# A change to a kernel

A Trainium2 kernel in raw Bass. Each change is traced through the code before it is run; then its result is given, and at the end why.

## The inputs

From the reference program:

~~~python
D_MODEL = 2048
BATCH = 1
SEQ = 256
DEPTH = 1
DEC_BATCH = 1
DEC_SEQ = 64
PAST_LEN = 128
CHUNK = 64
N_PAST_CHUNKS = 8
A_REACH = N_PAST_CHUNKS * CHUNK
HEAD_DIM = 128
H_A = 8
H_B = 8
W_A = H_A * HEAD_DIM
W_B = H_B * HEAD_DIM
REL_CLIP = 128
N_REL = 2 * REL_CLIP + 1
D_FF = 4 * D_MODEL
D_PLE = 256
Q_BLOCK = 128
RMS_EPS = 1e-6
D_IN = 3 * W_A + 3 * W_B + H_B + 2 * D_MODEL
SPLITS = [int(s) for s in np.cumsum([W_A, W_A, W_A, W_B, W_B, W_B, H_B, D_MODEL])]
SCALE = HEAD_DIM ** -0.5
NEG = -1e30
kernel_name = 'hybrid_chunkband_fox_stream_step'
_drawn_inputs = setup_inputs
def setup_inputs(seed: int = 0) -> dict:
    key = jax.random.key(seed)
    ks = jax.random.split(key, 32)
    f32 = jnp.float32
    la = min(A_REACH, PAST_LEN)
    def nrm(k, shape, scale=1.0):
        return jax.random.normal(k, shape, f32) * scale
    def gain(k, shape):
        return 1.0 + 0.05 * jax.random.normal(k, shape, f32)
    return {
        'x_prompt': nrm(ks[0], (BATCH, SEQ, D_MODEL)),
        'x_sample': nrm(ks[1], (DEC_BATCH, DEC_SEQ, D_MODEL)),
        'p_prompt': nrm(ks[2], (DEPTH, BATCH, SEQ, D_PLE)),
        'p_sample': nrm(ks[3], (DEPTH, DEC_BATCH, DEC_SEQ, D_PLE)),
        'cache_a_k': nrm(ks[4], (DEPTH, DEC_BATCH, la, H_A, HEAD_DIM)),
        'cache_a_v': nrm(ks[5], (DEPTH, DEC_BATCH, la, H_A, HEAD_DIM)),
        'cache_b_k': nrm(ks[6], (DEPTH, DEC_BATCH, PAST_LEN, H_B, HEAD_DIM)),
        'cache_b_v': nrm(ks[7], (DEPTH, DEC_BATCH, PAST_LEN, H_B, HEAD_DIM)),
        'cache_b_logf': jax.nn.log_sigmoid(3.0 + nrm(ks[8], (DEPTH, DEC_BATCH, PAST_LEN, H_B))),
        'g_mix': gain(ks[9], (DEPTH, D_MODEL)),
        'w_in': nrm(ks[10], (DEPTH, D_MODEL, D_IN), D_MODEL ** -0.5),
        'b_f': 3.0 + 0.5 * jax.random.normal(ks[11], (DEPTH, H_B), f32),
        'rel_bias': nrm(ks[12], (DEPTH, H_A, N_REL), 0.1),
        'w_a_proj': nrm(ks[13], (DEPTH, W_A, D_MODEL), W_A ** -0.5),
        'w_b_proj': nrm(ks[14], (DEPTH, W_B, D_MODEL), W_B ** -0.5),
        'w_o': nrm(ks[15], (DEPTH, D_MODEL, D_MODEL), D_MODEL ** -0.5),
        'g_mlp': gain(ks[16], (DEPTH, D_MODEL)),
        'w_up': nrm(ks[17], (DEPTH, D_MODEL, D_FF), D_MODEL ** -0.5),
        'w_down': nrm(ks[18], (DEPTH, D_FF, D_MODEL), D_FF ** -0.5),
        'g_ple': gain(ks[19], (DEPTH, D_MODEL)),
        'w_ple_gate': nrm(ks[20], (DEPTH, D_MODEL, D_MODEL), D_MODEL ** -0.5),
        'w_ple_proj': nrm(ks[21], (DEPTH, D_PLE, D_MODEL), D_PLE ** -0.5),
        'g_final': gain(ks[22], (D_MODEL,)),
    }
def setup_inputs(seed=0):
    import zlib
    import numpy as np
    out = dict(_drawn_inputs(seed))
    spreads = {}
    factors = {'cache_b_logf': 20.643, 'rel_bias': 7.67, 'g_ple': 22.38}
    for name, (base, spread) in spreads.items():
        noise = np.random.default_rng([zlib.crc32(name.encode()), seed]).standard_normal(out[name].shape)
        drawn = base * np.exp(spread * noise) if base else spread * noise
        out[name] = __import__('jax').numpy.asarray(drawn.astype(out[name].dtype))
    for name, factor in factors.items():
        out[name] = (out[name] * factor).astype(out[name].dtype)
    return out
~~~

## The kernel

This version passes the check below. Parts that the changes do not touch are left out, as marked.

~~~python
import numpy as np
import concourse.bass as bass
from concourse import mybir
F32 = mybir.dt.float32
F32R = mybir.dt.float32r
ALU = mybir.AluOpType
ACT = mybir.ActivationFunctionType
AX_X = mybir.AxisListType.X
P = 128
D_MODEL = 2048
HEADS = 8
HD = 128
PAST = 128
NEW = 64
SEQ = 256
TOK = NEW + SEQ
KEYS = PAST + TOK
KB = D_MODEL // P
D_FF = 4 * D_MODEL
QUARTERS = D_FF // D_MODEL
D_PLE = 256
CHUNK = 64
SLAB_KB = 8
SLAB = SLAB_KB * P
SLOTS = 4
EPS = 1e-6
SCALE = HD ** -0.5
NEG = -1e30
REL_CLIP = 128
BIAS_ROW = 384
S0, S1 = 0, PAST + NEW
P0, P1, P2 = S1, S1 + P, S1 + P + SEQ
UNITS = 2 * HEADS
T_UNIT = 0
T_MERGE = T_UNIT + 3 * UNITS
T_OUT = T_MERGE + 3 * KB
T_FF = T_OUT + KB
T_PLE = T_FF + QUARTERS * 2 * KB
T_GATE = T_PLE + 2
T_END = T_GATE + KB
MIX, MLP, PLE, FINAL = range(4)
HEAD = 3
HEAD_SLABS = [2 * t for t in range(HEAD)] + [2 * t + 1 for t in range(HEAD)]
HEAD_BANKS = (2, 3, 0)
X_CHUNKS = ((0, 2), (2, 2), (4, 4), (8, 4), (12, 4))
WF_GROUPS = 4
WF_STEP = P // WF_GROUPS
LAST_TOK = TOK - 2 * P
Y_BLOCKS = 4
HALF_KB = KB // 2
Y_PIECES = ((0, 0), (0, 1), (1, 0), (1, 1), (2, 0), (2, 1), (0, 2), (0, 3), (1, 2), (1, 3))
Y_COLS = (0, D_MODEL, 2 * D_MODEL)
Y_BANKS = (0, 1, 6, 7, 4 + (T_GATE + KB - 1) % 2)
SUM_BANKS = (2, 3, 4 + T_GATE % 2)
class Panel:
    def __init__(self, first, stride=0, turn=0):
        self.first, self.stride, self.turn = first, stride, turn
        self.half = first % 2
    def plus(self, n):
        return Panel(self.first + n, self.stride, self.turn)
    def count(self, per=1, add=0):
        fixed = per * self.first + add
        return fixed + self.turn * (per * self.stride) if self.stride else fixed
    def loads(self):
        fixed = 16 * (self.first // 2 + 1)
        return fixed + self.turn * (8 * self.stride) if self.stride else fixed
class Unit:
    def __init__(self, head, mixer):
        self.head, self.mixer = head, mixer
    def count(self, per=1, add=0):
        return self.head * (2 * per) + (per * self.mixer + add)
def hybrid_layer(nc, io):
    from contextlib import ExitStack
    with ExitStack() as ctx:
        def sb(name, shape, dt=F32):
            return ctx.enter_context(nc.sbuf_tensor(name, shape, dt))
        def sem(name):
            return ctx.enter_context(nc.semaphore(name))
        def under(name, shape, dt=F32):
            guard = nc.sbuf_tensor(name, shape, dt)
            t = guard.__enter__()
            guard.__exit__(None, None, None)
            return t
        w_raw = sb("w_raw", [P, SLOTS, SLAB])
        w_hi = sb("w_hi", [P, SLOTS, SLAB], F32R)
        w_lo = sb("w_lo", [P, SLOTS, SLAB], F32R)
# ... lines 87 to 90 left out
        o_lo = sb("o_lo", [P, KB * TOK], F32R)
        y_rows = under("y_rows", [P, 2 * D_MODEL + D_MODEL // 2])
        m_hi = sb("m_hi", [P, KB * TOK], F32R)
        wf_raw = sb("wf_raw", [P, KB * HEADS])
        wf = sb("wf", [P, KB * HEADS])
        m_lo = sb("m_lo", [P, KB * TOK], F32R)
        gains = sb("gains", [P, 4 * KB])
        b_f = sb("b_f", [HEADS, 1])
        ident = sb("ident", [P, P])
        ones = sb("ones", [P, P])
        rstd = sb("rstd", [P, TOK])
        mean = sb("mean", [P, TOK])
        ssq = sb("ssq", [P, TOK])
        sq = sb("sq", [P, TOK])
        eps = sb("eps", [P, 1])
        neg_max = sb("neg_max", [P, 3])
        unused = sb("unused", [P, 1])
        exp_sum = sb("exp_sum", [P, 3])
        inv_sum = sb("inv_sum", [P, 3])
        f_query = sb("f_query", [P, 3])
        tmp = sb("tmp", [P, 6 * TOK])
        h = under("h", [P, KB * TOK])
        q_t = [sb(f"q_t{m}", [P, TOK]) for m in range(2)]
        k_t = [sb(f"k_t{m}", [P, KEYS]) for m in range(2)]
        v_t = [sb(f"v_t{m}", [P, NEW + TOK]) for m in range(2)]
        v_cache = [sb(f"v_cache{m}", [P, HD]) for m in range(2)]
        v_rows = sb("v_rows", [P, 3 * HD])
        bias = [sb(f"bias{m}", [P, P2]) for m in range(2)]
        f_keys = sb("f_keys", [P, KEYS])
        probs = sb("probs", [P, P2])
        probs_t = sb("probs_t", [P, 512])
        logf = sb("logf", [HEADS, KEYS])
        f_sum = f_keys
        banks = ctx.enter_context(nc.psum_tensor("banks", [P, 8, 512], F32))
        SCORES, SAMPLE, VALUES, TURNED = 4, 5, 6, 7
        SUMS = VALUES
        GATE_BANK = 4
        FORGET = SAMPLE
        o_acc = banks[:, VALUES, 0:TOK]
        bias_rows = nc.dram_tensor("bias_rows", [HEADS, P, 2 * P], F32).ap()
        f_rows = nc.dram_tensor("f_rows", [HEADS, KEYS], F32).ap()
        def blk(t, n, count=1):
            return t[:, bass.ds(n * TOK, count * TOK)]
        def tm(n, count=1):
            return tmp[:, n * TOK:(n + count) * TOK]
        def squares(c):
            return ple_part[:, c * 4 * TOK:(c + 1) * 4 * TOK]
        def gain(which, n):
            return gains[:, bass.ds(n + which * KB, 1)]
        def f32(ap):
            return ap.bitcast(F32)
        s_slab = [sem(f"slab_loaded{i}") for i in range(SLOTS)]
        s_whi = sem("slab_hi_ready")
        s_wlo = sem("slab_lo_ready")
        s_mul = sem("slab_multiplied")
        s_acc = sem("acc_read")
        s_x = [sem(f"x_chunk_loaded{i}") for i in range(len(X_CHUNKS))]
        s_first = sem("first_quarter_loaded")
        s_first_hi = sem("first_quarter_hi_ready")
        s_first_lo = sem("first_quarter_lo_ready")
        s_wf = sem("forget_weights_loaded")
        s_wf_g = sem("forget_weights_gained")
        s_fmul = sem("forget_parts_multiplied")
        s_fcopy = sem("forget_parts_copied")
        s_fadd = sem("forget_parts_added")
        s_facc = sem("forget_logits_read")
        s_small = sem("gains_loaded")
        s_forget = sem("forget_inputs_loaded")
        s_h = sem("h_loaded")
        s_const = sem("constants_ready")
        s_zero = sem("pads_zeroed")
        s_eps = sem("eps_ready")
        s_xhi = sem("x_hi_ready")
        s_xlo = sem("x_split")
# ... lines 165 to 215 left out
        def acc_count(t, add=1):
            return t.count(1, add - (2 if t.first >= T_GATE else 0))
        def token_half(t, half):
            return t[:, half * (TOK // 2):(half + 1) * (TOK // 2)]
        def tokens_of(t, rows, block=0):
            last = block * TOK + min(rows * P + P, TOK)
            return t[:, last - P:last]
        def y_piece(n, at_bank):
            rows, group = Y_PIECES[n]
            first = Y_COLS[rows] + group * Y_BLOCKS * P
            if at_bank:
                return banks[:, Y_BANKS[n % len(Y_BANKS)], 0:Y_BLOCKS * P]
            return y_rows[:, first:first + Y_BLOCKS * P]
        def by_engine(n, e):
            return (n + 1 - e) // 2
        def after(eng, s, value):
            if not isinstance(value, int) or value > 0:
                eng.wait_ge(s, value)
        def stand(eng, s, value):
            eng.wait_ge(s, value)
            eng.sem_inc(s_pass, 1)
        block = ctx.enter_context(nc.Block())
        @block.sync
        def _(sp):
            def load_x(c):
                first, blocks = X_CHUNKS[c]
                cols = slice(first * TOK, (first + blocks) * TOK)
                sp.dma_start(h[:, cols], io["x_t"][:, cols]).then_inc(s_x[c], 16)
            def load_slab(s, slot):
                sp.dma_start(w_raw[:, slot, :], s).then_inc(s_slab[slot], 16)
            w = io["w_slabs"]
            sp.dma_start(gains[:, :], io["gains"]).then_inc(s_small, 16)
            for c in range(3):
                load_x(c)
            load_slab(w[1], 1)
            load_slab(w[2], 2)
            for c in range(3, len(X_CHUNKS)):
                load_x(c)
            load_slab(w[3], 3)
            slabs = 2 * T_END
            first = SLOTS + (slabs - SLOTS) % SLOTS
            for s in range(SLOTS, first):
                sp.wait_ge(s_wlo, s - SLOTS + 1)
                load_slab(w[s], s % SLOTS)
            with sp.Fori(0, (slabs - first) // SLOTS) as i:
                for j in range(SLOTS):
                    s = first + j
                    split = sp.snap(i * SLOTS + (s - SLOTS + 1))
                    sp.wait_ge(s_wlo, split)
                    load_slab(w[bass.ds(i * SLOTS + s, 1)].rearrange("a p n -> (a p) n"), s % SLOTS)
            for pair in range(len(Y_PIECES) // 2):
                rows, group = Y_PIECES[2 * pair]
                cols = slice(group * Y_BLOCKS * P, (group + 2) * Y_BLOCKS * P)
                src = y_rows[:, Y_COLS[rows] + cols.start:Y_COLS[rows] + cols.stop]
                sp.wait_ge(s_scaled[0], pair + 1)
                sp.wait_ge(s_scaled[1], pair + 1)
                dst = io["y"][rows * P:rows * P + P, cols] if rows < 2 else io["y_last"]
                sp.dma_start(dst, src).then_inc(s_stored, 16)
            sp.wait_ge(s_stored, 16 * (len(Y_PIECES) // 2))
        @block.tensor
        def _(pe):
            def multiply(t, hi, lo, ready=None, value=None, bank_read=False, second=None, between=None, base=0):
                pe_bank = base + t.half
                if bank_read:
                    pe.wait_ge(s_acc, t.first - 1)
                for half in range(2):
                    if half and between:
                        between()
                    pe.wait_ge(s_wlo, t.count(2, half + 1))
                    slot = 2 * t.half + half
                    for kk in range(SLAB_KB):
                        k = half * SLAB_KB + kk
                        if k == KB - 1 and ready:
                            pe.wait_ge(ready, value)
                        bank = pe_bank if second is None or half == 0 else second
                        out = banks[:, bank, 0:TOK]
                        ws = slice(kk * P, (kk + 1) * P)
                        xs = slice(k * TOK, (k + 1) * TOK)
                        lo_k, hi_k = (0, KB - 1) if second is None else (half * SLAB_KB, half * SLAB_KB + SLAB_KB - 1)
                        nc.tensor.matmul(out, w_hi[:, slot, ws], hi[:, xs], start=k == lo_k, stop=False)
                        nc.tensor.matmul(out, w_hi[:, slot, ws], lo[:, xs], start=False, stop=False)
                        mm = nc.tensor.matmul(out, w_lo[:, slot, ws], hi[:, xs], start=False, stop=k == hi_k)
                    mm.then_inc(s_mul, 1)
            def token_sums(n, value):
                pe.wait_ge(s_ssq, value)
                nc.tensor.matmul(banks[:, SUMS, 0:TOK], ones[:, :], ssq[:, :], start=True, stop=True).then_inc(s_sum, 1)
            def scores(u):
                m = u.mixer
                q, k, v = q_t[m], k_t[m], v_t[m]
                pe.wait_ge(s_acc, u.count(3, T_UNIT + 3))
                pe.wait_ge(s_ld[m], u.head * 80 + 80)
                after(pe, s_logit, u.count(2))
                nc.tensor.matmul(banks[:, SCORES, 0:P], q[:, NEW:NEW + P], k[:, S1:S1 + P], start=True, stop=True)
                nc.tensor.matmul(banks[:, SCORES, P:P + SEQ], q[:, NEW + P:TOK], k[:, S1:KEYS], start=True, stop=True)
                nc.tensor.matmul(banks[:, SAMPLE, S0:S1], q[:, 0:P], k[:, 0:S1], start=True, stop=True).then_inc(s_score, 1)
            def turn(u, whole):
                pe.wait_ge(s_prob, u.count(3, 2 if whole else 1))
                after(pe, s_tcopy, u.count())
                b = banks[:, TURNED, 0:3 * P]
                tr = nc.tensor.transpose(b[:, 0:P], probs[:, P0:P1], ident[:, :])
                if whole:
                    nc.tensor.transpose(b[:, P:2 * P], probs[:, P1:P1 + P], ident[:, :])
                    tr = nc.tensor.transpose(b[:, 2 * P:3 * P], probs[:, P1 + P:P2], ident[:, :])
                tr.then_inc(s_turn, 1)
            def attend(u):
                pe.wait_ge(s_tcopy, u.count(1, 1))
                pe.wait_ge(s_sturned, u.count(1, 1))
                pe.wait_ge(s_vrows, u.count(1, 1))
                after(pe, s_olo, u.count())
                vc = v_cache[u.mixer]
                new, first, second = (v_rows[:, j * HD:(j + 1) * HD] for j in range(3))
                nc.tensor.matmul(o_acc[:, 0:NEW], vc[:, :], probs_t[:, 0:NEW], start=True, stop=False)
                nc.tensor.matmul(o_acc[:, 0:NEW], new, probs_t[:, NEW:P], start=False, stop=True)
                nc.tensor.matmul(o_acc[:, NEW:NEW + P], first, probs_t[:, P:2 * P], start=True, stop=True)
                nc.tensor.matmul(o_acc[:, NEW + P:TOK], first, probs_t[:, 2 * P:3 * P], start=True, stop=False)
                nc.tensor.matmul(o_acc[:, NEW + P:TOK], second, probs_t[:, 3 * P:4 * P], start=False, stop=True).then_inc(s_pv, 1)
            def mix_in(t, between=None, bank_read=False):
                multiply(t, x_hi, x_lo, between=between, bank_read=bank_read)
            def unit(t, earlier, before, whole=False):
                mix_in(t)
                if earlier:
                    attend(earlier)
                scores(before)
                mix_in(t.plus(1))
                mix_in(t.plus(2), between=lambda: turn(before, whole))
            def merge(t, first=False):
                multiply(t, o_hi, o_lo, s_olo if first else None, UNITS, second=2 + t.half)
            def head_step(t, k, slot):
                out = banks[:, HEAD_BANKS[t], 0:TOK]
                ws, xs = slice(k % SLAB_KB * P, (k % SLAB_KB + 1) * P), slice(k * TOK, (k + 1) * TOK)
                nc.tensor.matmul(out, w_hi[:, slot, ws], x_hi[:, xs], start=k == 0, stop=False)
                nc.tensor.matmul(out, w_hi[:, slot, ws], x_lo[:, xs], start=False, stop=False)
                return nc.tensor.matmul(out, w_lo[:, slot, ws], x_hi[:, xs], start=False, stop=k == KB - 1)
            def forget_parts():
                for first in range(0, KB, WF_GROUPS):
                    for g in range(WF_GROUPS):
                        k = first + g
                        out = banks[g * WF_STEP:g * WF_STEP + HEADS, FORGET, 0:TOK]
                        mm = nc.tensor.matmul(out, wf[:, k * HEADS:(k + 1) * HEADS], blk(h, k), start=first == 0, stop=first + WF_GROUPS == KB)
                mm.then_inc(s_fmul, 1)
            pe.wait_ge(s_idle, 1)
            for cols in (512,) * 13 + (256,) * 4:
                nc.tensor.matmul(banks[:, TURNED, 0:cols], blk(m_lo, 8, 2)[:, 0:P], blk(m_lo, 8, 2)[:, 0:cols], start=True, stop=True)
            for half in range(2):
                for t in range(HEAD):
                    s = half * HEAD + t
                    for k in range(half * SLAB_KB, (half + 1) * SLAB_KB):
                        if t == 0:
                            pe.wait_ge(s_xlo, k + 1)
                        if s == 0 and k == 0:
                            pe.wait_ge(s_first_lo, 1)
                        elif k % SLAB_KB == (SLAB_KB // 2 if s == 0 else 0):
                            pe.wait_ge(s_wlo, s + 1)
                        mm = head_step(t, k, s % SLOTS)
                    mm.then_inc(s_mul, 1)
                    if s == HEAD:
                        pe.wait_ge(s_wf_g, 1)
                        forget_parts()
            pe.wait_ge(s_const, 3)
            token_sums(0, 1)
            mix_in(Panel(T_UNIT + 3))
            pe.wait_ge(s_facc, 1)
            scores(Unit(0, 0))
            mix_in(Panel(T_UNIT + 4))
            mix_in(Panel(T_UNIT + 5))
            turn(Unit(0, 0), True)
# ... lines 382 to 390 left out
            def last_scores():
                attend(Unit(HEADS - 1, 0))
                scores(last)
# ... lines 394 to 406 left out
            with pe.Fori(0, KB // 2) as i:
                for j in range(2):
                    multiply(Panel(T_OUT + j, 2, i), m_hi, m_lo, None if j else s_mlo, KB)
            def up(t, first=False):
                multiply(t, x_hi, x_lo, s_xlo if first else None, 2 * KB)
            def down(t, quarter):
                multiply(t, o_hi, o_lo, None if t.half == (T_FF + 1) % 2 else s_olo, quarter * KB + 2 * KB)
# ... lines 414 to 445 left out
            def gate(t, between=None):
                multiply(t, x_hi, x_lo, between=between, base=GATE_BANK)
# ... lines 448 to 472 left out
            def keep_busy(count):
                for n in range(count):
                    nc.tensor.transpose(banks[:, Y_BANKS[-1], 0:P], ident[:, :], ident[:, :])
# ... lines 476 to 495 left out
        def _(act):
            def split_weights(t, halves=(0, 1)):
                for half in halves:
                    slot = 2 * t.half + half
                    act.wait_ge(s_slab[slot], t.loads())
                    after(act, s_mul, t.count(2, half - SLOTS + 1))
                    nc.scalar.activation(w_hi[:, slot, :], w_raw[:, slot, :], ACT.Copy).then_inc(s_whi, 1)
            def split_slab(s):
                act.wait_ge(s_slab[s % SLOTS], 16 * (s // SLOTS + 1))
                after(act, s_mul, s - SLOTS + 1)
                nc.scalar.activation(w_hi[:, s % SLOTS, :], w_raw[:, s % SLOTS, :], ACT.Copy).then_inc(s_whi, 1)
            def root(n):
                act.wait_ge(s_sum, n)
                nc.scalar.activation(mean[:, :], banks[:, SUMS, 0:TOK], ACT.Sqrt, bias=eps[:, :], scale=1.0 / D_MODEL).then_inc(s_root, 1)
            def ready_root():
                nc.scalar.activation(unused[:, :], ones[:, 0:1], ACT.Sqrt)
            def load_unit(u):
# ... lines 513 to 516 left out
                def head(t):
                    return t[bass.ds(i, 1)].rearrange("a p n -> (a p) n")
# ... lines 519 to 523 left out
                else:
                    after(act, s_bias[1], i * 3)
                    act.dma_start(f_keys[:, :], f_rows[bass.ds(i, 1), :].broadcast_to([P, KEYS])).then_inc(s_ld[1], 16)
                    act.dma_start(f_query[:, 1:3], bass.AP(tensor=f_rows.tensor, offset=i * KEYS + S1,
                                                           ap=[[1, P], [P, 2]]),
                                  allow_slow_non_contiguous=True).then_inc(s_ld[1], 16)
                    act.dma_start(f_query[0:NEW, 0:1], bass.AP(tensor=f_rows.tensor, offset=i * KEYS + PAST,
                                                               ap=[[1, NEW], [1, 1]]),
                                  allow_slow_non_contiguous=True).then_inc(s_ld[1], 16)
                act.dma_start(k_t[m][:, 0:PAST], head(io["k_cache_t"][m])).then_inc(s_ld[m], 16)
                act.dma_start(v_cache[m][:, :], head(io["v_cache"][m])).then_inc(s_ld[m], 16)
            def store_kv(u):
                m, i = u.mixer, u.head
                act.wait_ge(s_acc, u.count(3, T_UNIT + 3))
                for j, src in ((0, k_t[m][:, PAST:KEYS]), (1, v_t[m][:, NEW:NEW + TOK])):
                    out = io["kv_t"][2 * m + j][bass.ds(i, 1)].rearrange("a p n -> (a p) n")
                    act.dma_start(out, src).then_inc(s_kv[m], 16)
            def exps(u):
                after(act, s_inv, u.count())
                for n, (rows, c, a, b) in enumerate(((P, 1, P0, P1), (P, 2, P1, P2), (NEW, 0, S0, S1))):
                    act.wait_ge(s_max, u.count(3, n + 1))
                    nc.scalar.activation(probs[0:rows, a:b], probs[0:rows, a:b], ACT.Exp, bias=neg_max[0:rows, c:c + 1],
                                         accum_out=exp_sum[0:rows, c:c + 1]).then_inc(s_exp, 1)
            def copy_turned(u, whole=False):
                act.wait_ge(s_turn, u.count(1, 1))
                after(act, s_pv, u.count())
                cols = 3 * P if whole else P
                nc.scalar.activation(probs_t[:, P:P + cols], banks[:, TURNED, 0:cols], ACT.Copy).then_inc(s_tcopy, 1)
            def split_output(u):
                stand(act, s_pv, u.count(1, 1))
                nc.scalar.activation(blk(o_hi, u.head + HEADS * u.mixer), o_acc, ACT.Copy).then_inc(s_ohi, 1)
            quarter_cols = SLAB // 2
            act.dma_start(w_raw[:, 0, 0:quarter_cols], io["w_slabs"][0][:, 0:quarter_cols]).then_inc(s_first, 16)
            act.dma_start(w_raw[:, 0, quarter_cols:SLAB], io["w_slabs"][0][:, quarter_cols:SLAB]).then_inc(s_slab[0], 16)
            act.dma_start(wf_raw[:, :], io["w_forget"]).then_inc(s_wf, 16)
            act.dma_start(b_f[:, :], io["b_f"]).then_inc(s_forget, 16)
            act.dma_start(logf[:, 0:PAST], io["logf_cache_t"]).then_inc(s_forget, 16)
            act.wait_ge(s_const, 3)
            ready_root()
            act.wait_ge(s_small, 16)
            for c, (first, blocks) in enumerate(X_CHUNKS):
                act.wait_ge(s_x[c], 16)
                for n in range(first, first + blocks):
                    nc.scalar.activation(blk(x_hi, n), blk(h, n), ACT.Copy, scale=gain(MIX, n)).then_inc(s_xhi, 1)
                if c == 0:
                    act.wait_ge(s_first, 16)
                    nc.scalar.activation(w_hi[:, 0, 0:quarter_cols], w_raw[:, 0, 0:quarter_cols], ACT.Copy).then_inc(s_first_hi, 1)
                elif c == 1:
                    act.wait_ge(s_slab[0], 16)
                    nc.scalar.activation(w_hi[:, 0, quarter_cols:SLAB], w_raw[:, 0, quarter_cols:SLAB], ACT.Copy).then_inc(s_whi, 1)
                elif c == 2:
                    split_slab(1)
                    split_slab(2)
            split_slab(3)
            def square(c):
                nc.scalar.activation(squares(c), blk(h, 4 * c, 4), ACT.Square).then_inc(s_sqa, 1)
            square(0)
            square(1)
            split_slab(4)
            square(2)
            square(3)
            split_slab(5)
            rel = io["rel_rows"]
            act.dma_start(bias_rows, bass.AP(tensor=rel.tensor, offset=P - 1, ap=[[BIAS_ROW, HEADS], [-1, P], [1, 2 * P]])).then_inc(s_brow, 16)
            act.dma_start(io["rolled"][0], io["cache_a_k"][PAST - CHUNK:PAST, :]).then_inc(s_out, 16)
            act.dma_start(io["rolled"][1], io["cache_a_v"][PAST - CHUNK:PAST, :]).then_inc(s_out, 16)
            split_weights(Panel(3))
            act.wait_ge(s_fmul, 1)
            for g in range(1, WF_GROUPS):
                nc.scalar.activation(tm(2 + g)[0:HEADS], banks[g * WF_STEP:g * WF_STEP + HEADS, FORGET, 0:TOK], ACT.Copy).then_inc(s_fcopy, 1)
            root(1)
            act.wait_ge(s_xlo, KB)
            act.wait_ge(s_ssq, 1)
            act.wait_ge(s_brow, 16)
# ... lines 598 to 608 left out
            act.dma_start(f_rows, f_sum[0:HEADS, :]).then_inc(s_fst, 16)
            act.dma_start(io["logf_t"], logf[:, PAST:KEYS]).then_inc(s_out, 16)
            split_weights(Panel(7), (0,))
            copy_turned(Unit(0, 0), True)
# ... lines 613 to 615 left out
            def unit(t, earlier, before, this, whole=False):
                split_weights(t.plus(2))
                split_output(earlier)
                store_kv(before)
                exps(before)
                load_unit(this)
                split_weights(t.plus(3))
                split_weights(t.plus(4), (0,))
                copy_turned(before, whole)
                split_weights(t.plus(4), (1,))
# ... lines 626 to 633 left out
            def sigmoid(t, src, dst):
                act.wait_ge(s_acc, acc_count(t))
                nc.scalar.activation(tm(dst), tm(src), ACT.Sigmoid).then_inc(s_gate, 1)
            def merged(n):
                stand(act, s_merged, n + 1)
                nc.scalar.activation(blk(m_hi, n), tm(4), ACT.Copy).then_inc(s_mhi, 1)
            def merge(t, n):
                split_weights(t.plus(2))
                sigmoid(t, 0, 1)
                split_weights(t.plus(3))
                sigmoid(t.plus(1), 2, 3)
                split_weights(t.plus(4))
                merged(n)
# ... lines 647 to 670 left out
            def residual(t, n, which):
                stand(act, s_acc, acc_count(t))
                nc.scalar.activation(blk(x_hi, n), blk(h, n), ACT.Copy, scale=gain(which, n)).then_inc(s_xhi, 1)
# ... lines 674 to 678 left out
            def hidden(t, number, n):
                split_weights(t.plus(2))
                stand(act, s_sqr, number + 1)
                nc.scalar.activation(blk(o_hi, n), tm(1), ACT.Copy).then_inc(s_ohi, 1)
# ... lines 683 to 722 left out
            def gate(t, n, ahead):
                if ahead:
                    split_weights(t.plus(2))
                sigmoid(t, 0, 1)
                stand(act, s_sq, n + (2 * KB + 1))
                nc.scalar.activation(blk(h, n), blk(h, n), ACT.Copy, scale=gain(FINAL, n)).then_inc(s_hg, 1)
# ... lines 729 to 746 left out
        def _(dve):
            def split_weights(t, halves=(0, 1)):
                for half in halves:
                    slot = 2 * t.half + half
                    dve.wait_ge(s_whi, t.count(2, half + 1))
                    nc.vector.tensor_tensor(w_lo[:, slot, :], w_raw[:, slot, :], f32(w_hi[:, slot, :]), ALU.subtract).then_inc(s_wlo, 1)
            def summed(t, base=0):
                dve.wait_ge(s_mul, t.count(2, 2))
                return banks[:, base + t.half, 0:TOK]
            def inverse_rms(n):
                dve.wait_ge(s_root, n)
                nc.vector.reciprocal(rstd[:, :], mean[:, :]).then_inc(s_rstd, 1)
                dve.wait_ge(s_rstd, n)
            def split_input(n, which, number):
                dve.wait_ge(s_xhi, number + 1)
                nc.vector.scalar_tensor_tensor(out=blk(x_lo, n), in0=blk(h, n), scalar=gain(which, n), in1=f32(blk(x_hi, n)),
                                               op0=ALU.mult, op1=ALU.subtract).then_inc(s_xlo, 1)
# ... lines 764 to 786 left out
            def invert(u):
                dve.wait_ge(s_exp, u.count(3, 3))
                after(dve, s_prob, u.count(3))
                nc.vector.reciprocal(inv_sum[:, :], exp_sum[:, :]).then_inc(s_inv, 1)
            def split_output(u):
                dve.wait_ge(s_ohi, u.count(1, 1))
                n = u.head + HEADS * u.mixer
                nc.vector.tensor_tensor(blk(o_lo, n), o_acc, f32(blk(o_hi, n)), ALU.subtract).then_inc(s_olo, 1)
            def by_block(t, first, count, stride, at):
                return t[:, first:first + count * stride].rearrange("p (n c) -> p n c", n=count)[:, :, at:at + 32]
            def turn_values(u, rows=range(4)):
                if 0 in rows:
                    after(dve, s_pv, u.count())
                    dve.wait_ge(s_acc, u.count(3, T_UNIT + 3))
                for i in rows:
                    for j in range(4):
                        src = by_block(v_t[u.mixer][32 * i:32 * i + 32], 0, 3, P, 32 * j)
                        tr = nc.vector.transpose(by_block(v_rows[32 * j:32 * j + 32], 0, 3, P, 32 * i), src)
                if 3 in rows:
                    tr.then_inc(s_vrows, 1)
            def turn_second(u):
                dve.wait_ge(s_prob, u.count(3, 2))
                after(dve, s_pv, u.count())
                for i in range(4):
                    for j in range(4):
                        src = by_block(probs[32 * i:32 * i + 32], P1, 2, P, 32 * j)
                        nc.vector.transpose(by_block(probs_t[32 * j:32 * j + 32], 2 * P, 2, P, 32 * i), src)
            def turn_sample(u):
                dve.wait_ge(s_prob, u.count(3, 3))
                after(dve, s_pv, u.count())
                for i in range(NEW // 32):
                    for j in range(4):
                        src = by_block(probs[32 * i:32 * i + 32, 32 * j:32 * j + P], 0, 2, NEW, 0)
                        tr = nc.vector.transpose(by_block(probs_t[32 * j:32 * j + 32], 0, 2, NEW, 32 * i), src)
                tr.then_inc(s_sturned, 1)
            def split_slab(s):
                dve.wait_ge(s_whi, s + 1)
                nc.vector.tensor_tensor(w_lo[:, s % SLOTS, :], w_raw[:, s % SLOTS, :], f32(w_hi[:, s % SLOTS, :]), ALU.subtract).then_inc(s_wlo, 1)
            nc.vector.memset(f32(blk(m_lo, 8, 2)[:, 0:512]), 0.0).then_inc(s_idle, 1)
            nc.vector.memset(exp_sum[:, :], 1.0).then_inc(s_zero, 1)
            nc.vector.memset(eps[:, :], EPS).then_inc(s_eps, 1)
            dve.wait_ge(s_small, 16)
            quarter_cols = SLAB // 2
            for c, (first, blocks) in enumerate(X_CHUNKS):
                for n in range(first, first + blocks):
                    split_input(n, MIX, n)
                if c == 0:
                    dve.wait_ge(s_first_hi, 1)
                    nc.vector.tensor_tensor(w_lo[:, 0, 0:quarter_cols], w_raw[:, 0, 0:quarter_cols], f32(w_hi[:, 0, 0:quarter_cols]),
                                            ALU.subtract).then_inc(s_first_lo, 1)
                elif c == 1:
                    dve.wait_ge(s_whi, 1)
                    nc.vector.tensor_tensor(w_lo[:, 0, quarter_cols:SLAB], w_raw[:, 0, quarter_cols:SLAB], f32(w_hi[:, 0, quarter_cols:SLAB]),
                                            ALU.subtract).then_inc(s_wlo, 1)
                elif c == 2:
                    split_slab(1)
                    split_slab(2)
            split_slab(3)
            dve.wait_ge(s_wf, 16)
            nc.vector.tensor_tensor(wf[:, :].rearrange("p (k c) -> p k c", c=HEADS), wf_raw[:, :].rearrange("p (k c) -> p k c", c=HEADS),
                                    gains[:, MIX * KB:(MIX + 1) * KB].unsqueeze(2).broadcast_to([P, KB, HEADS]), ALU.mult).then_inc(s_wf_g, 1)
            dve.wait_ge(s_sqa, 2)
            nc.vector.tensor_tensor(squares(0), squares(0), squares(1), ALU.add).then_inc(s_sqd, 1)
            split_slab(4)
            dve.wait_ge(s_sqa, 4)
            nc.vector.tensor_tensor(squares(2), squares(2), squares(3), ALU.add).then_inc(s_sqd, 1)
            dve.wait_ge(s_sqd, 2)
            nc.vector.tensor_tensor(squares(0), squares(0), squares(2), ALU.add).then_inc(s_sqd, 1)
# ... lines 855 to 861 left out
            def head_sum(t):
                dve.wait_ge(s_mul, HEAD + t + 1)
                return banks[:, HEAD_BANKS[t], 0:TOK]
            lf = [tm(n)[0:HEADS] for n in range(6)]
# ... lines 866 to 868 left out
            nc.vector.tensor_tensor(lf[0], lf[1], rstd[0:HEADS, :], ALU.mult).then_inc(s_facc, 1)
            dve.wait_ge(s_xlo, KB)
            dve.wait_ge(s_ssq, 1)
            dve.wait_ge(s_fmul, 1)
# ... lines 873 to 878 left out
            def step(ins, n):
                ins.then_inc(s_fdve, 1)
                dve.wait_ge(s_fdve, n)
# ... lines 882 to 937 left out
            def gate_logits(t, dst, base=0):
                nc.vector.tensor_tensor(tm(dst), summed(t, base), rstd[:, :], ALU.mult).then_inc(s_acc, 1)
            def merge(t, n):
                acc = summed(t)
                dve.wait_ge(s_gate, n * 2 + 2)
                nc.vector.tensor_tensor(tm(4), acc, tm(1), ALU.mult).then_inc(s_branch, 1)
                nc.vector.tensor_tensor(tm(5), banks[:, 2 + t.half, 0:TOK], tm(3), ALU.mult).then_inc(s_acc, 1)
                dve.wait_ge(s_branch, n + 1)
                dve.wait_ge(s_acc, acc_count(t))
                nc.vector.tensor_tensor(tm(4), tm(4), tm(5), ALU.add).then_inc(s_merged, 1)
                dve.wait_ge(s_mhi, n + 1)
                nc.vector.tensor_tensor(blk(m_lo, n), tm(4), f32(blk(m_hi, n)), ALU.subtract).then_inc(s_mlo, 1)
            def merge_all(t, n):
                gate_logits(t, 0)
                split_weights(t.plus(2))
                gate_logits(t.plus(1), 2)
                split_weights(t.plus(3))
                merge(t.plus(2), n)
                split_weights(t.plus(4))
# ... lines 957 to 976 left out
            def add_to_h(t, n):
                nc.vector.tensor_tensor(blk(h, n), summed(t), blk(h, n), ALU.add).then_inc(s_acc, 1)
# ... lines 979 to 985 left out
            def hidden(t, number, n):
                acc = summed(t)
                nc.vector.scalar_tensor_tensor(out=tm(0), in0=acc, scalar=0.0, in1=rstd[:, :],
                                               op0=ALU.max, op1=ALU.mult).then_inc(s_acc, 1)
                dve.wait_ge(s_ohi, number + (UNITS + 1))
                nc.vector.tensor_tensor(blk(o_lo, n), tm(1), f32(blk(o_hi, n)), ALU.subtract).then_inc(s_olo, 1)
# ... lines 992 to 1034 left out
            def gate(t, n, ahead):
                gate_logits(t, 0, GATE_BANK)
                if ahead:
                    split_weights(t.plus(2))
                dve.wait_ge(s_gate, n + (2 * KB + 1))
                nc.vector.tensor_tensor(tm(2), tm(1), blk(ple_part, n), ALU.mult).then_inc(s_plep, 1)
                dve.wait_ge(s_plep, n + 1)
                nc.vector.tensor_tensor(blk(h, n), blk(h, n), tm(2), ALU.add).then_inc(s_hfin, 1)
# ... lines 1043 to 1091 left out
            def normalise(u):
                stand(pool, s_inv, u.count(1, 1))
                for rows, c, a, e in ((P, 1, P0, P1), (P, 2, P1, P2), (NEW, 0, S0, S1)):
                    nc.gpsimd.tensor_scalar(probs[0:rows, a:e], probs[0:rows, a:e], inv_sum[0:rows, c:c + 1], None, ALU.mult).then_inc(s_prob, 1)
# ... lines 1096 to 1109 left out
            def add_squares(done, ready, value, blocks=KB):
                pool.wait_ge(s_sum, done + 1)
                nc.gpsimd.memset(ssq[:, :], 0.0).then_inc(s_sqp, 1)
                pool.wait_ge(s_sqp, cleared[done])
                with pool.Fori(0, blocks) as n:
                    stand(pool, s_ssq, n + (done * KB + 1))
                    stand(pool, ready, n + value)
                    nc.gpsimd.tensor_tensor(sq[:, :], blk(h, n), blk(h, n), ALU.mult).then_inc(s_sq, 1)
                    pool.wait_ge(s_sq, n + (done * KB + 1))
                    nc.gpsimd.tensor_tensor(ssq[:, :], ssq[:, :], sq[:, :], ALU.add).then_inc(s_ssq, 1)
# ... lines 1120 to 1134 left out
def slabs_of(w):
    rows, cols = w.shape
    s = w.reshape(rows // SLAB, SLAB_KB, P, cols // P, P).transpose(3, 0, 2, 1, 4)
    return s.reshape(cols // P, rows // SLAB, P, SLAB)
def kernel(**inputs):
# ... lines 1140 to 1146 left out
    def put(first, panels):
        slabs[2 * first:2 * first + 2 * len(panels)] = panels.reshape(-1, P, SLAB)
# ... lines 1149 to 1161 left out
    put(T_PLE, proj.reshape(2, 2, P, SLAB))
    put(T_GATE, slabs_of(a["w_ple_gate"][0]))
    slabs[0:2 * HEAD] = slabs[HEAD_SLABS]
    def by_block(sample, prompt):
        t = np.concatenate([sample.reshape(NEW, -1), prompt.reshape(SEQ, -1)], 0)
        return np.ascontiguousarray(t.T.reshape(-1, P, TOK).transpose(1, 0, 2).reshape(P, -1))
    gains = np.stack([a["g_mix"][0], a["g_mlp"][0], a["g_ple"][0], a["g_final"]], 0)
    table = a["rel_bias"][0][:, ::-1]
    rel = np.concatenate([np.repeat(table[:, 0:1], REL_CLIP - 1, 1), table], 1)[:, 0:BIAS_ROW]
    arrays = {
        "w_slabs": slabs,
        "w_forget": np.ascontiguousarray(w_forget),
        "x_t": by_block(a["x_sample"], a["x_prompt"]),
        "p_t": by_block(a["p_sample"], a["p_prompt"]),
        "gains": np.ascontiguousarray(gains.reshape(4, KB, P).transpose(2, 0, 1).reshape(P, 4 * KB)),
        "b_f": np.ascontiguousarray(a["b_f"].reshape(HEADS, 1)),
        "rel_rows": np.ascontiguousarray(rel),
        "logf_cache_t": np.ascontiguousarray(a["cache_b_logf"][0, 0].T),
        "k_cache_t": np.ascontiguousarray(np.stack([a["cache_a_k"][0, 0], a["cache_b_k"][0, 0]]).transpose(0, 2, 3, 1)),
        "v_cache": np.ascontiguousarray(np.stack([a["cache_a_v"][0, 0], a["cache_b_v"][0, 0]]).transpose(0, 2, 1, 3)),
        "cache_a_k": np.ascontiguousarray(a["cache_a_k"].reshape(PAST, wa)),
# ... lines 1183 to 1192 left out
    io = {n: nc.dram_tensor("in_" + n, v.shape, F32, kind="ExternalInput").ap() for n, v in arrays.items()}
    io |= {n: nc.dram_tensor("out_" + n, s, F32, kind="ExternalOutput").ap() for n, s in outputs.items()}
# ... lines 1195 to 1201 left out
    def prompt(t):
        return np.ascontiguousarray(t[NEW:])[None, None]
    def sample(t):
        return np.ascontiguousarray(t[0:NEW])[None, None]
    def band(j):
        return np.concatenate([rolled[j], kv[j][0:NEW]], 0)[None, None]
# ... lines 1208 to 1211 left out
~~~

## The check

Each version is built for the chip and then run in the instruction-level simulator with its race detector on. The run must end, and the outputs must be finite and agree with the reference within bounds. A version can fail by a data race, a semaphore race, a deadlock, NaN or inf, wrong values, a read of memory that it has not written, or a refusal by the build. The simulator fills memory that was never written with NaN and refuses most reads of bytes that still belong to an earlier tile.

## Change 1, to the kernel above

~~~diff
--- before.py
+++ after.py
@@ -42,7 +42,9 @@
 HEAD = 3
 HEAD_SLABS = [2 * t for t in range(HEAD)] + [2 * t + 1 for t in range(HEAD)]
 HEAD_BANKS = (2, 3, 0)
-X_CHUNKS = ((0, 2), (2, 2), (4, 4), (8, 4), (12, 4))
+X_CHUNKS = ((0, 1), (1, 1), (2, 2), (4, 4), (8, 4), (12, 4))
+HALF_BLOCKS = SLAB_KB // 2
+HALF_SLAB = SLAB // 2
 WF_GROUPS = 4
 WF_STEP = P // WF_GROUPS
 LAST_TOK = TOK - 2 * P
@@ -94,7 +96,6 @@
         wf_raw = sb("wf_raw", [P, KB * HEADS])
         wf = sb("wf", [P, KB * HEADS])
         m_lo = sb("m_lo", [P, KB * TOK], F32R)
-        gains = sb("gains", [P, 4 * KB])
         b_f = sb("b_f", [HEADS, 1])
         ident = sb("ident", [P, P])
         ones = sb("ones", [P, P])
@@ -109,6 +110,8 @@
         inv_sum = sb("inv_sum", [P, 3])
         f_query = sb("f_query", [P, 3])
         tmp = sb("tmp", [P, 6 * TOK])
+        gains_x = under("gains_x", [P, 4 * KB + TOK])
+        gains = sb("gains", [P, 4 * KB])
         h = under("h", [P, KB * TOK])
         q_t = [sb(f"q_t{m}", [P, TOK]) for m in range(2)]
         k_t = [sb(f"k_t{m}", [P, KEYS]) for m in range(2)]
@@ -145,16 +148,15 @@
         s_mul = sem("slab_multiplied")
         s_acc = sem("acc_read")
         s_x = [sem(f"x_chunk_loaded{i}") for i in range(len(X_CHUNKS))]
-        s_first = sem("first_quarter_loaded")
-        s_first_hi = sem("first_quarter_hi_ready")
-        s_first_lo = sem("first_quarter_lo_ready")
+        s_half = [sem(f"first_half_slab_loaded{i}") for i in range(HEAD)]
+        s_half_hi = sem("first_half_slab_hi_ready")
+        s_half_lo = sem("first_half_slab_lo_ready")
         s_wf = sem("forget_weights_loaded")
         s_wf_g = sem("forget_weights_gained")
         s_fmul = sem("forget_parts_multiplied")
         s_fcopy = sem("forget_parts_copied")
         s_fadd = sem("forget_parts_added")
         s_facc = sem("forget_logits_read")
-        s_small = sem("gains_loaded")
         s_forget = sem("forget_inputs_loaded")
         s_h = sem("h_loaded")
         s_const = sem("constants_ready")
@@ -244,14 +246,16 @@
             def load_slab(s, slot):
                 sp.dma_start(w_raw[:, slot, :], s).then_inc(s_slab[slot], 16)
             w = io["w_slabs"]
-            sp.dma_start(gains[:, :], io["gains"]).then_inc(s_small, 16)
-            for c in range(3):
+            sp.dma_start(gains_x[:, :], io["gains_x"]).then_inc(s_x[0], 16)
+            for c in range(1, 4):
                 load_x(c)
-            load_slab(w[1], 1)
-            load_slab(w[2], 2)
-            for c in range(3, len(X_CHUNKS)):
-                load_x(c)
+            for s in range(HEAD):
+                sp.dma_start(w_raw[:, s, HALF_SLAB:SLAB], w[s][:, HALF_SLAB:SLAB]).then_inc(s_slab[s], 16)
+            load_x(4)
             load_slab(w[3], 3)
+            load_x(5)
+            sp.dma_start(b_f[:, :], io["b_f"]).then_inc(s_forget, 16)
+            sp.dma_start(logf[:, 0:PAST], io["logf_cache_t"]).then_inc(s_forget, 16)
             slabs = 2 * T_END
             first = SLOTS + (slabs - SLOTS) % SLOTS
             for s in range(SLOTS, first):
@@ -326,8 +330,7 @@
                 new, first, second = (v_rows[:, j * HD:(j + 1) * HD] for j in range(3))
                 nc.tensor.matmul(o_acc[:, 0:NEW], vc[:, :], probs_t[:, 0:NEW], start=True, stop=False)
                 nc.tensor.matmul(o_acc[:, 0:NEW], new, probs_t[:, NEW:P], start=False, stop=True)
-                nc.tensor.matmul(o_acc[:, NEW:NEW + P], first, probs_t[:, P:2 * P], start=True, stop=True)
-                nc.tensor.matmul(o_acc[:, NEW + P:TOK], first, probs_t[:, 2 * P:3 * P], start=True, stop=False)
+                nc.tensor.matmul(o_acc[:, NEW:TOK], first, probs_t[:, P:3 * P], start=True, stop=False)
                 nc.tensor.matmul(o_acc[:, NEW + P:TOK], second, probs_t[:, 3 * P:4 * P], start=False, stop=True).then_inc(s_pv, 1)
             def mix_in(t, between=None, bank_read=False):
                 multiply(t, x_hi, x_lo, between=between, bank_read=bank_read)
@@ -354,25 +357,35 @@
                         mm = nc.tensor.matmul(out, wf[:, k * HEADS:(k + 1) * HEADS], blk(h, k), start=first == 0, stop=first + WF_GROUPS == KB)
                 mm.then_inc(s_fmul, 1)
             pe.wait_ge(s_idle, 1)
-            for cols in (512,) * 13 + (256,) * 4:
+            for cols in (512,) * 10 + (256,) * 2:
                 nc.tensor.matmul(banks[:, TURNED, 0:cols], blk(m_lo, 8, 2)[:, 0:P], blk(m_lo, 8, 2)[:, 0:cols], start=True, stop=True)
-            for half in range(2):
+            for first in range(0, SLAB_KB, HALF_BLOCKS):
                 for t in range(HEAD):
-                    s = half * HEAD + t
-                    for k in range(half * SLAB_KB, (half + 1) * SLAB_KB):
+                    for k in range(first, first + HALF_BLOCKS):
                         if t == 0:
                             pe.wait_ge(s_xlo, k + 1)
-                        if s == 0 and k == 0:
-                            pe.wait_ge(s_first_lo, 1)
-                        elif k % SLAB_KB == (SLAB_KB // 2 if s == 0 else 0):
-                            pe.wait_ge(s_wlo, s + 1)
-                        mm = head_step(t, k, s % SLOTS)
-                    mm.then_inc(s_mul, 1)
-                    if s == HEAD:
-                        pe.wait_ge(s_wf_g, 1)
-                        forget_parts()
-            pe.wait_ge(s_const, 3)
-            token_sums(0, 1)
+                        if k == 0:
+                            pe.wait_ge(s_half_lo, t + 1)
+                        elif k == HALF_BLOCKS:
+                            pe.wait_ge(s_wlo, t + 1)
+                        mm = head_step(t, k, t)
+                    if first:
+                        mm.then_inc(s_mul, 1)
+            pe.wait_ge(s_wf_g, 1)
+            pe.wait_ge(s_x[len(X_CHUNKS) - 1], 16)
+            forget_parts()
+            for t in range(HEAD):
+                s = HEAD + t
+                for k in range(SLAB_KB, KB):
+                    if t == 0:
+                        pe.wait_ge(s_xlo, k + 1)
+                    if k == SLAB_KB:
+                        pe.wait_ge(s_wlo, s + 1)
+                    if t == HEAD - 1 and k == SLAB_KB + HALF_BLOCKS:
+                        pe.wait_ge(s_const, 3)
+                        token_sums(0, 1)
+                    mm = head_step(t, k, s % SLOTS)
+                mm.then_inc(s_mul, 1)
             mix_in(Panel(T_UNIT + 3))
             pe.wait_ge(s_facc, 1)
             scores(Unit(0, 0))
@@ -552,29 +565,32 @@
             def split_output(u):
                 stand(act, s_pv, u.count(1, 1))
                 nc.scalar.activation(blk(o_hi, u.head + HEADS * u.mixer), o_acc, ACT.Copy).then_inc(s_ohi, 1)
-            quarter_cols = SLAB // 2
-            act.dma_start(w_raw[:, 0, 0:quarter_cols], io["w_slabs"][0][:, 0:quarter_cols]).then_inc(s_first, 16)
-            act.dma_start(w_raw[:, 0, quarter_cols:SLAB], io["w_slabs"][0][:, quarter_cols:SLAB]).then_inc(s_slab[0], 16)
+            for s in range(HEAD):
+                act.dma_start(w_raw[:, s, 0:HALF_SLAB], io["w_slabs"][s][:, 0:HALF_SLAB]).then_inc(s_half[s], 16)
             act.dma_start(wf_raw[:, :], io["w_forget"]).then_inc(s_wf, 16)
-            act.dma_start(b_f[:, :], io["b_f"]).then_inc(s_forget, 16)
-            act.dma_start(logf[:, 0:PAST], io["logf_cache_t"]).then_inc(s_forget, 16)
             act.wait_ge(s_const, 3)
             ready_root()
-            act.wait_ge(s_small, 16)
-            for c, (first, blocks) in enumerate(X_CHUNKS):
+            def split_x(c):
+                first, blocks = X_CHUNKS[c]
                 act.wait_ge(s_x[c], 16)
                 for n in range(first, first + blocks):
                     nc.scalar.activation(blk(x_hi, n), blk(h, n), ACT.Copy, scale=gain(MIX, n)).then_inc(s_xhi, 1)
-                if c == 0:
-                    act.wait_ge(s_first, 16)
-                    nc.scalar.activation(w_hi[:, 0, 0:quarter_cols], w_raw[:, 0, 0:quarter_cols], ACT.Copy).then_inc(s_first_hi, 1)
-                elif c == 1:
-                    act.wait_ge(s_slab[0], 16)
-                    nc.scalar.activation(w_hi[:, 0, quarter_cols:SLAB], w_raw[:, 0, quarter_cols:SLAB], ACT.Copy).then_inc(s_whi, 1)
-                elif c == 2:
-                    split_slab(1)
-                    split_slab(2)
+            def split_first_half(s):
+                act.wait_ge(s_half[s], 16)
+                nc.scalar.activation(w_hi[:, s, 0:HALF_SLAB], w_raw[:, s, 0:HALF_SLAB], ACT.Copy).then_inc(s_half_hi, 1)
+            split_first_half(0)
+            split_x(0)
+            split_x(1)
+            split_x(2)
+            split_first_half(1)
+            split_first_half(2)
+            split_x(3)
+            for s in range(HEAD):
+                act.wait_ge(s_slab[s], 16)
+                nc.scalar.activation(w_hi[:, s, HALF_SLAB:SLAB], w_raw[:, s, HALF_SLAB:SLAB], ACT.Copy).then_inc(s_whi, 1)
+            split_x(4)
             split_slab(3)
+            split_x(5)
             def square(c):
                 nc.scalar.activation(squares(c), blk(h, 4 * c, 4), ACT.Square).then_inc(s_sqa, 1)
             square(0)
@@ -825,23 +841,29 @@
             nc.vector.memset(f32(blk(m_lo, 8, 2)[:, 0:512]), 0.0).then_inc(s_idle, 1)
             nc.vector.memset(exp_sum[:, :], 1.0).then_inc(s_zero, 1)
             nc.vector.memset(eps[:, :], EPS).then_inc(s_eps, 1)
-            dve.wait_ge(s_small, 16)
-            quarter_cols = SLAB // 2
-            for c, (first, blocks) in enumerate(X_CHUNKS):
+            def split_x(c):
+                first, blocks = X_CHUNKS[c]
                 for n in range(first, first + blocks):
                     split_input(n, MIX, n)
-                if c == 0:
-                    dve.wait_ge(s_first_hi, 1)
-                    nc.vector.tensor_tensor(w_lo[:, 0, 0:quarter_cols], w_raw[:, 0, 0:quarter_cols], f32(w_hi[:, 0, 0:quarter_cols]),
-                                            ALU.subtract).then_inc(s_first_lo, 1)
-                elif c == 1:
-                    dve.wait_ge(s_whi, 1)
-                    nc.vector.tensor_tensor(w_lo[:, 0, quarter_cols:SLAB], w_raw[:, 0, quarter_cols:SLAB], f32(w_hi[:, 0, quarter_cols:SLAB]),
-                                            ALU.subtract).then_inc(s_wlo, 1)
-                elif c == 2:
-                    split_slab(1)
-                    split_slab(2)
+            def split_first_half(s):
+                dve.wait_ge(s_half_hi, s + 1)
+                nc.vector.tensor_tensor(w_lo[:, s, 0:HALF_SLAB], w_raw[:, s, 0:HALF_SLAB], f32(w_hi[:, s, 0:HALF_SLAB]),
+                                        ALU.subtract).then_inc(s_half_lo, 1)
+            split_first_half(0)
+            dve.wait_ge(s_x[0], 16)
+            split_x(0)
+            split_x(1)
+            split_x(2)
+            split_first_half(1)
+            split_first_half(2)
+            split_x(3)
+            for s in range(HEAD):
+                dve.wait_ge(s_whi, s + 1)
+                nc.vector.tensor_tensor(w_lo[:, s, HALF_SLAB:SLAB], w_raw[:, s, HALF_SLAB:SLAB], f32(w_hi[:, s, HALF_SLAB:SLAB]),
+                                        ALU.subtract).then_inc(s_wlo, 1)
+            split_x(4)
             split_slab(3)
+            split_x(5)
             dve.wait_ge(s_wf, 16)
             nc.vector.tensor_tensor(wf[:, :].rearrange("p (k c) -> p k c", c=HEADS), wf_raw[:, :].rearrange("p (k c) -> p k c", c=HEADS),
                                     gains[:, MIX * KB:(MIX + 1) * KB].unsqueeze(2).broadcast_to([P, KB, HEADS]), ALU.mult).then_inc(s_wf_g, 1)
@@ -1165,15 +1187,16 @@
     def by_block(sample, prompt):
         t = np.concatenate([sample.reshape(NEW, -1), prompt.reshape(SEQ, -1)], 0)
         return np.ascontiguousarray(t.T.reshape(-1, P, TOK).transpose(1, 0, 2).reshape(P, -1))
+    x_t = by_block(a["x_sample"], a["x_prompt"])
     gains = np.stack([a["g_mix"][0], a["g_mlp"][0], a["g_ple"][0], a["g_final"]], 0)
     table = a["rel_bias"][0][:, ::-1]
     rel = np.concatenate([np.repeat(table[:, 0:1], REL_CLIP - 1, 1), table], 1)[:, 0:BIAS_ROW]
     arrays = {
         "w_slabs": slabs,
         "w_forget": np.ascontiguousarray(w_forget),
-        "x_t": by_block(a["x_sample"], a["x_prompt"]),
+        "x_t": x_t,
         "p_t": by_block(a["p_sample"], a["p_prompt"]),
-        "gains": np.ascontiguousarray(gains.reshape(4, KB, P).transpose(2, 0, 1).reshape(P, 4 * KB)),
+        "gains_x": np.ascontiguousarray(np.concatenate([gains.reshape(4, KB, P).transpose(2, 0, 1).reshape(P, 4 * KB), x_t[:, 0:TOK]], 1)),
         "b_f": np.ascontiguousarray(a["b_f"].reshape(HEADS, 1)),
         "rel_rows": np.ascontiguousarray(rel),
         "logf_cache_t": np.ascontiguousarray(a["cache_b_logf"][0, 0].T),
~~~

### Trace

1. The hunks, in order.
- `X_CHUNKS` becomes six chunks. `HALF_BLOCKS` = 4, `HALF_SLAB` = 512.
- `gains` moves to just before `h`, behind a new `gains_x = under(..., [P, 4*KB + TOK])`, [128, 384].
- `s_first*` become `s_half[0..2]`, `s_half_hi`, `s_half_lo`. `s_small` is removed.
- Sync: one DMA into `gains_x` on `s_x[0]`; second halves of slabs 0..2 on `s_slab[s]`; the `b_f` and `logf` loads move here.
- `attend`: two matmuls into bank 6 become one over `o_acc[:, NEW:TOK]`.
- Tensor head: fewer warm-ups, a new loop order, earlier `forget_parts` and `token_sums(0, 1)`.
- Scalar and Vector: reordered splits of x and of half slabs.
- Host: `gains_x` is the gains followed by `x_t[:, 0:TOK]`.

2. Layout of `gains_x`. `under` enters and exits the guard, so later allocations start at its address. `gains` is 64 floats, 256 bytes, and `h` follows. `gains_x` covers 1536 bytes: 256 of `gains`, then 1280 bytes, block 0 of `h`. The host array has the same order. The tensors after `h = under` (`q_t[0]`, ...) begin at the start of `h` as before. Total space is unchanged, since `gains` only moved.

Who writes `gains` and `blk(h, 0)` under those names before the first read? No instruction does: `load_x` now starts at chunk 1, and both are written through the name `gains_x`. The bytes are the intended ones if no padding falls between `gains` and `h`. 256 bytes is a multiple of 32 and of 64; the Trainium skill does not say how the allocator aligns. On timing, Scalar reads after `act.wait_ge(s_x[0], 16)` in `split_x(0)`, Vector after `dve.wait_ge(s_x[0], 16)`. What stays open is whether the simulator counts these bytes as belonging to an earlier tile. `gains_x` is released before `gains` and `h` exist, and is the writer here. This is the exposed point of the change.

3. `s_small`. The printed uses (sync DMA, act wait, dve wait) all go. The diff shows no other hunk, and any remaining use in the left-out lines cannot be seen. Later reads of `gains` on Vector (the `wf` product, `split_input`) and Scalar (`residual`, `gate`) stand behind each engine's own `s_x[0]` wait.

4. Slab semaphores. Slots 0..2 each receive 16 on `s_slab[s]` from the second-half DMA, slot 3 from `load_slab(w[3], 3)`. Slab 4 in slot 0: `split_slab(4)` waits `16 * (4 // 4 + 1)` = 32, the same as before. Each in-flight DMA has its own semaphore (`s_half[s]` against `s_slab[s]`). `s_whi` counts 1, 2, 3 for second halves, 4 for slab 3. `s_wlo` counts likewise.

Can the sync reload overwrite a first half still being read? Slab 4 waits `s_wlo >= 1`, the second-half subtract of slot 0. The first-half subtract of slot 0 is an earlier Vector instruction. The Trainium skill, "PSUM — Partial Sum Buffer", gives the Vector queue as strict FIFO, which is issue order. A chain is also available: Vector's `split_input` waits on `s_xhi`, but that covers Scalar only. Scalar's first-half read is closed by `dve.wait_ge(s_half_hi, s + 1)`, which precedes the `s_wlo` increment. Vector's own first-half read is separated from that increment by eight `split_input` instructions for slot 0 and at least four for slots 1 and 2, all issued in between on the same datapath. A detector that does not carry earlier same-engine reads along would flag it; the risk is small.

5. Tensor head, trip `first = 0`. t = 0: k = 0..3 waits `s_xlo` 1..4 and `s_half_lo >= 1`; it reads columns 0:512 of slot 0. t = 1 and 2 wait `s_half_lo` 2 and 3. No increment. Trip `first = 4`: t = 0 waits `s_xlo` 5..8; each t waits `s_wlo >= t + 1` for columns 512:1024 and then raises `s_mul` to t + 1. `split_slab(4)` waits `s_mul >= 1` before rewriting `w_hi` slot 0. The Trainium skill, "TensorE: Matmul & The Clock Gate", says matmuls start and end in program order, so that increment covers the earlier slot-0 reads too. The groups use banks 2, 3, 0, with `start=k == 0` once each, so no group clears another's bits.

Second loop: s = 3, 4, 5 use slots 3, 0, 1 after `s_wlo` 4, 5, 6, and raise `s_mul` to 4, 5, 6, matching `head_sum`'s `HEAD + t + 1`.

6. Deadlock at the start? Scalar: half 0, x blocks 0..3, halves 1 and 2, blocks 4..7, second halves, blocks 8..11, slab 3, blocks 12..15. Every wait there is a DMA without a preceding wait (`after(act, s_mul, 0)` is skipped for slab 3). Vector follows the same order and waits only on Scalar. `s_xhi` and `s_xlo` still count blocks 0..15 in order.

7. `forget_parts` reads all 16 blocks of `h`. Blocks 0..7 are covered through `s_xlo >= 8`, blocks 12..15 by `s_x[5]`. Blocks 8..11 (`s_x[4]`)? `s_wf_g` is raised by Vector after `split_x(5)`, whose waits on `s_xhi` follow Scalar's `s_x[4]` wait, so `pe.wait_ge(s_wf_g, 1)` closes it. `s_wf_g` needs nothing from Tensor.

8. `token_sums(0, 1)` at t = 2, k = 12 waits `s_ssq >= 1`. Tensor has then raised `s_mul` to 5. The squares need `s_sqa` 4, behind `split_slab(4)` (`s_mul >= 1`). The producer of `s_ssq` 1 is not printed; Vector lines 855 to 861 are left out. `head_sum`, which would need `s_mul >= 6`, is defined after them. `split_slab(5)` needs `s_mul >= 2` and `s_wlo >= 2` for its load, and Tensor already holds `s_wlo >= 6` at k = 8. No printed line makes a cycle. The sum goes to bank 6, the open group is in bank 0, so its `start=True` touches nothing there.

9. `attend`. The merged matmul writes columns 64:320, N = 256, from `probs_t[:, 128:384]`, both halves with `first`: the same two products as before. Its `start=True` clears bank 6's bits, keeps data in 0:64, and sets bits on 64:320. The last matmul adds onto 192:320. Columns 64:192 get no `stop=True`; the Trainium skill, "PSUM — Partial Sum Buffer", says `last_mm` has no observable effect on hardware. Values are unchanged, and `s_pv` stays on the last matmul.

10. `s_forget` still receives 2 × 16 from two DMAs. Its waiter is in left-out lines; only a wait for 32 is sound, and the pair is unchanged apart from the queue. The DMAs are plain fp32 copies, legal from sync.

11. Weighing. Counts, slots, banks and waits close on printed lines, and no fault is certain. The riskiest new access is the read of `gains` and `blk(h, 0)` written through `gains_x`; its ordering is closed by the two `wait_ge(s_x[0], 16)` lines and its address by 256 bytes directly ahead of `h`. A refusal of that aliased read ranks first among possible faults, then a race report on the first-half `w_raw` read, then an unseen wait near `s_ssq`. The version is expected to pass.

Verdict before the run: it passes the check (chance of passing: 77 in 100).

### Result

The version read memory that it had not written, or went out of bounds.

~~~text
RuntimeError: Attempt to read data for sbuf tensor h (id: 35) accessed memory that's potentially conflicting with
  - gains_x (line 83, 
~~~

## Trying a fix

Step 2 left this open: `h` is read, in bytes written through the separate tensor `gains_x`. Both orderly waits on `s_x[0]` cannot change that ownership, and `gains` has the same slip. Writer and readers must share one tensor; views keep the single load. The message is cut.

~~~diff
--- before.py
+++ after.py
@@ -111,7 +111,8 @@
         f_query = sb("f_query", [P, 3])
         tmp = sb("tmp", [P, 6 * TOK])
-        gains_x = under("gains_x", [P, 4 * KB + TOK])
-        gains = sb("gains", [P, 4 * KB])
-        h = under("h", [P, KB * TOK])
+        gains_x = under("gains_x", [P, 4 * KB + KB * TOK])
+        gains_room = sb("gains_room", [P, 4 * KB])
+        gains = gains_x[:, 0:4 * KB]
+        h = gains_x[:, 4 * KB:4 * KB + KB * TOK]
         q_t = [sb(f"q_t{m}", [P, TOK]) for m in range(2)]
         k_t = [sb(f"k_t{m}", [P, KEYS]) for m in range(2)]
@@ -247,5 +248,5 @@
                 sp.dma_start(w_raw[:, slot, :], s).then_inc(s_slab[slot], 16)
             w = io["w_slabs"]
-            sp.dma_start(gains_x[:, :], io["gains_x"]).then_inc(s_x[0], 16)
+            sp.dma_start(gains_x[:, 0:4 * KB + TOK], io["gains_x"]).then_inc(s_x[0], 16)
             for c in range(1, 4):
                 load_x(c)
~~~

The load and every printed read of `gains` and `h` now name `gains_x`. `gains_room` holds the 256 bytes of the gains, so `q_t[0]` and its followers cover only the part of `h`; the space total is unchanged. The risks are a left-out line that needs `h` as a tensor rather than a view, ownership tracked more coarsely than by byte, and a hidden fault in the reordered head. These seem smaller than the chance that it passes. Chance of passing: 77 in 100.

The patched version passed the check.

The run confirms that a shared name removes the refusal; the patched version was not run on a chip. The patch puts the load and the reads under one tensor and also fixes `h` 256 bytes behind `gains`, where two allocations had only implied it. If they were adjacent before, the program's accesses are unchanged and the patch only quiets the check. It adds no order and keeps the single load.

## Why change 1 failed

The stated check decides: it refuses most reads of bytes that still belong to another tensor. Before the change, `load_x(0)` wrote blocks 0 and 1 as `h`, and `gains` had its own DMA, so each was read under the name that wrote it.

Likely only the checker objects: the waits order the reads, and the data is right if `h` starts directly behind `gains`. This was not run on a chip.

The trace in hindsight. Step 2 found the fact, "No instruction does ... both are written through the name `gains_x`", and then left it undecided: "What stays open is whether the simulator counts these bytes as belonging to an earlier tile." The check states that most such reads are refused, so the finding should have decided the verdict.

Step 11 then closed the read by "the two `wait_ge(s_x[0], 16)` lines and its address by 256 bytes directly ahead of `h`". Order and address do not change which tensor owns the bytes. No schedule could avoid the refusal, so step 11's "no fault is certain" was false.

The byte counts of step 2 and the semaphore counts of steps 4, 5 and 8 hold on recount. Step 6 was inexact without effect on the result: Vector does not wait "only on Scalar", since it also has `dve.wait_ge(s_x[0], 16)`, and Scalar's sequence stands behind `act.wait_ge(s_const, 3)`. The second possible fault of step 11, Vector's first-half `w_raw` read against the slot reload, stands unchanged in the patched version and drew no report there.

To carry over. When a change merges loads by writing through a new tensor laid over others, check that every byte read through each overlaid tensor was last written through that same tensor; views of one tensor count as that tensor. A semaphore wait and a matching address do not satisfy the simulator's ownership check.
